# A change to a kernel

A Trainium2 kernel in raw Bass. Each change is traced through the code before it is run; then its result is given, and at the end why.

## The inputs

From the reference program:

~~~python
D_MODEL = 1024
BATCH = 1
SEQ = 256
DEPTH = 2
MIX_WIDTH = D_MODEL
ATTN_WIDTH = MIX_WIDTH // 2
POOL_WIDTH = MIX_WIDTH - ATTN_WIDTH
HEAD_DIM = 64
N_HEADS = ATTN_WIDTH // HEAD_DIM
N_KV_HEADS = 2
GROUP = N_HEADS // N_KV_HEADS
KV_WIDTH = N_KV_HEADS * HEAD_DIM
WINDOW = 128
BLOCK = 128
ROT_DIM = HEAD_DIM // 4
ROPE_THETA = 500000.0
POOL_WINDOWS = (2, 4, 8, 16)
N_POOL_GROUPS = len(POOL_WINDOWS)
POOL_GROUP_WIDTH = POOL_WIDTH // N_POOL_GROUPS
IN_WIDTH = ATTN_WIDTH + 2 * KV_WIDTH + POOL_WIDTH
D_FF = ((int(np.ceil(8 * D_MODEL / 3)) + 255) // 256) * 256
N_MOD = 6
EPS = 1e-6
NEG_INF = -1e30
MLA_HEADS = 4
MLA_NOPE = 128
MLA_ROPE = 64
MLA_V = 128
MLA_Q_RANK = 384
MLA_KV_RANK = 256
MLA_ROPE_BASE = 10000.0
Q_BLOCK = 128
GLA_HEADS = 4
GLA_DK = 32
GLA_DV = 64
GLA_GATE_RANK = 16
GLA_GATE_NORM = 16.0
GLA_CHUNK = 64
RET_HEADS = 4
RET_DK = 32
RET_DV = 64
RET_CHUNK = 64
RET_ROPE_BASE = 10000.0
D_IN = sum(IN_SIZES)
D_FF_2 = 2816
CONV_W = 3
def setup_inputs(seed=0):
    out = dict(first_inputs(seed))
    for name, value in second_inputs(seed + 1).items():
        if name != "x":
            out[name + "_2"] = value
    return out
def setup_inputs(seed=0):
    import zlib
    import numpy as np
    out = dict(_drawn_inputs(seed))
    spreads = {}
    factors = {'g_pre_mix': 3.156,
     'g_pre_ffn': 2.994,
     'mla_q_norm_2': 8.0,
     'mla_kv_norm_2': 4.106,
     'mla_out_norm_2': 4.298,
     'gla_b_gate_2': 8.0,
     'gla_out_norm_2': 8.0,
     'ret_out_norm_2': 8.0,
     'ffn_norm_2': 4.291,
     'ffn_conv_b_2': 6.21,
     'final_norm_2': 2.802}
    for name, (base, spread) in spreads.items():
        noise = np.random.default_rng([zlib.crc32(name.encode()), seed]).standard_normal(out[name].shape)
        drawn = base * np.exp(spread * noise) if base else spread * noise
        out[name] = __import__('jax').numpy.asarray(drawn.astype(out[name].dtype))
    for name, factor in factors.items():
        out[name] = (out[name] * factor).astype(out[name].dtype)
    return out
~~~

## The kernel

This version passes the check below. Parts that the changes do not touch are left out, as marked.

~~~python
from contextlib import ExitStack
import numpy as np
import concourse.bass as bass
from concourse import mybir
F32 = mybir.dt.float32
F32R = mybir.dt.float32r
I32 = mybir.dt.int32
ALU = mybir.AluOpType
ACT = mybir.ActivationFunctionType
AX_X = mybir.AxisListType.X
P = 128
S = 256
D = 1024
KT = D // P
NL = 4
# ... lines 16 to 21 left out
HEAD_DIM = 64
ROT = 16
# ... lines 24 to 30 stand in the diff
    parts, at = [], {}
    def put(name, a):
# ... lines 33 to 98 left out
NVEC = (_n + P - 1) // P
ROWS = {(L, kind, w): n for n, (L, kind, w) in enumerate(
    (L, kind, w) for L in range(2) for w in range(2) for kind in ("shift", "scale", "gate"))}
# ... lines 102 to 110 left out
def ffn_units(L):
    lag = 1 if L < 2 else 2
    units = []
# ... lines 114 to 121 left out
def unit_list():
    units = []
    def add(kind, L, i, *ada):
# ... lines 125 to 133 left out
    for L in range(NL):
# ... lines 135 to 148 left out
UNITS = unit_list()
UNIT_NO = {u[0]: n for n, u in enumerate(UNITS)}
SPLITS = [u[0] for u in UNITS if u[0][0] != "ada"]
SPLIT_NO = {u: n for n, u in enumerate(SPLITS)}
def tiled(w):
    rows, cols = w.shape
# ... lines 155 to 161 left out
    for (kind, L, i), kt, cols in UNITS:
# ... lines 163 to 195 left out
def pack_vectors(a):
    rows = []
# ... lines 198 to 205 left out
    rows = np.concatenate(rows)
    rows = np.concatenate([rows, np.zeros((NVEC * P - len(rows), P), rows.dtype)])
# ... lines 208 to 213 left out
def build(nc, counts, a_x, a_pos, a_const, const_at, a_vec, a_w, a_ink, a_bias, a_norm, a_cnorm, a_sinks, a_gatew, a_poolw, a_c, out):
    ctx = ExitStack()
    with ctx:
# ... lines 217 to 226 left out
        def sig(name, *key, frees=None, by=1):
            s = sem(name)
            so_far[name] += by
            counts.value[(name, *key)] = so_far[name]
            if frees is not None:
                counts.freed_by[frees] = (name, *key)
            return s, by
        def due(name, *key):
            return sem(name), counts.value.get((name, *key), 1)
# ... lines 236 to 249 left out
        in_hi = sb("in_hi", [P, KT, S], F32R)
        in_lo = sb("in_lo", [P, KT, S], F32R)
# ... lines 252 to 255 left out
        bias, crow = shared[:, 0:1280], shared[:, 0:640]
        gates = shared[:, 0:1024].rearrange("p (t s) -> p t s", t=4)
        conv = shared[:, 1024:1536].rearrange("p (b s) -> p b s", b=2)
        rows = sb("rows", [P, 3, D])
        rstd = rows[:, 0, :].rearrange("p (b n) -> p b n", b=2)
# ... lines 261 to 267 left out
        ssq = sb("ssq", [P, 2, 2])
        sbias = sb("sbias", [P, 2, 1])
        tok_rstd = sb("tok_rstd", [P, 2, 2])
# ... lines 271 to 283 left out
        _, gained, scaled, normed, gtok, hid_hi, hid_lo = overlay(
            ("early", 2816, F32), ("gained", D, F32), ("scaled", D, F32), ("normed", D, F32), ("gtok", 1024, F32),
            ("hid_hi", RING * S, F32R), ("hid_lo", RING * S, F32R))
        junk = gtok[:, 0:512]
# ... lines 288 to 315 left out
        def k(name, a=0, b=None):
            lo, hi = (c - (const_late - const_mid if const_at[name][0] >= const_late else 0) for c in const_at[name])
            return const[:, lo + a:(hi if b is None else lo + b)]
# ... lines 319 to 325 left out
        def halves(unit):
            _, kt, cols = UNITS[UNIT_NO[unit]]
# ... lines 328 to 331 left out
        def cols(c):
            return slice(512 * c, 512 * (c + 1))
# ... lines 334 to 344 left out
        def ps(job):
            return psum[bank_of[job]]
        @block.tensor
        def _(pe):
            rotation, turn = [list(range(8))], [0]
            def banks(*numbers):
                rotation[0], turn[0] = list(numbers), 0
# ... lines 352 to 380 left out
            both = (in_hi, in_lo)
            def product(job, unit, src, wait=None, c0=0, n=2, bank=None, between=None):
                w = weights(unit, job)
                kts = UNITS[UNIT_NO[unit]][1]
                b = take(job, bank)
                order = [(i, t) for i in range(n) for t in range(kts)] if wait is None else [(i, t) for t in range(kts) for i in range(n)]
                for i, t in order:
                    if wait is not None and i == 0:
                        wait(t)
                    if between is not None and (i, t) == (1, 0):
                        between()
                    c = c0 + P * i
                    kw = {} if wait is None or n == 1 else {"skip_group_check": True}
# ... lines 394 to 403 stand in the diff
                                 start=(t == 0), stop=(t == kts - 1))
                return done
# ... lines 406 to 410 left out
            def turn_norm(N, T):
                for c in range(2):
                    pe.wait_ge(*due("normed", N, T, c))
                    transposes(("tr", N, T, c), [normed[:, 512 * c + P * i:512 * c + P * (i + 1)] for i in range(4)])
            def mixed_wait(L):
# ... lines 416 to 432 stand in the diff
                    if last:
                        done.then_inc(*sig(*job))
                if T == 1 and not last:
# ... lines 436 to 445 stand in the diff
                if N[0] == "final":
# ... lines 447 to 461 stand in the diff
                for c in range(2):
                    job = ("spread", L, kind, w, c)
                    b = take(job)
                    for i in range(4):
                        t = 4 * c + i
                        last = nc.tensor.matmul(b[:, P * i:P * (i + 1)], modcol[:, ROWS[(L, kind, w)], t:t + 1].to_broadcast([P, P]), k("ident"),
# ... lines 468 to 479 stand in the diff
                return run
            def both_halves(job_of, unit, c0=0, n=256):
                for T in range(2):
                    b = take(job_of(T))
                    tokens(b[:, c0:c0 + n], unit, job_of(1), T, n=n).then_inc(*sig(*job_of(T)))
            def attention_windowed(L):
# ... lines 486 to 535 left out
                else:
# ... lines 537 to 548 left out
                    for T in range(2):
                        tokens(two(ps(("in", 1, T, 2)), 1), ("in", 1, 4), ("in", 1, 1, 2), T).then_inc(*sig("in", 1, T, 2))
                scores_early()
                def turn_prob(n):
                    pe.wait_ge(*due("prob", L, n))
                    p_ = prob[:, n, :]
                    cut = (lambda i: p_[:, 257 * (i // 2) + P * (i % 2):][:, 0:P]) if n < 4 else (lambda i: p_[:, 128 * i + i:][:, 0:P])
                    transposes(("probT", L, n), [cut(i) for i in range(4)])
                banks(0, 1, 4, 6, 5, 7, 4, 6, 5, 7, 4, 6, 5, 7)
                pe.wait_ge(*due("const_mid", 0))
                for i in range(2):
                    pe.wait_ge(*due("tok", L, 1, 2))
                    job = ("pool", L, i)
# ... lines 562 to 595 left out
                    last.then_inc(*sig(*job))
# ... lines 597 to 602 stand in the diff
                banks(0, 3, 6, 7, 2)
# ... lines 604 to 631 left out
                for T in range(2):
                    take(("vm", L, T))
                    tokens(ps(("vm", L, T))[:, :], ("ukv", L, 0), ("vm", L, T), T, src=ckv, c0=512, n=512).then_inc(*sig("vm", L, T))
# ... lines 635 to 714 left out
            def feed_forward(L):
# ... lines 716 to 718 left out
                        b = take(("gu", L, f)) if T == 0 else ps(("gu", L, f))
# ... lines 720 to 735 left out
                if L + 1 == NL:
                    following = None
                elif L + 1 < 2:
                    following = front("in0", ("mix", L + 1), L + 1, [("in", L + 1, 0), ("in", L + 1, 1)])
                else:
                    following = front("z01", ("mix", L + 1), L + 1, [("z", L + 1, 0), ("z", L + 1, 1)])
# ... lines 742 to 784 left out
        def _(pool):
# ... lines 786 to 825 left out
            def scale(N, L, w):
# ... lines 827 to 878 left out
        def _(sc):
# ... lines 880 to 882 left out
            for T, dst in enumerate((scaled, gained)):
                nc.scalar.activation(dst[:, :], x[:, T, :], ACT.Square, accum_out=ssq[:, T, 0:1]).then_inc(*sig("squared", ("mix", 0), T, 0))
            sc.wait_ge(*due("c_in", 0))
            nc.scalar.activation(c_row[:, :], c_row[:, :], ACT.Silu).then_inc(*sig("c_act", 0))
# ... lines 887 to 928 stand in the diff
                    copy(("spread", L, kind, w, c), rows[:, slot, cols(c)], ps(("spread", L, kind, w, c))[:, :], "row", L, kind, w, c)
            def by_tile(bank):
                return bank[:, :].rearrange("p (t s) -> p t s", s=P)
            def copy(job, dst, src, name, *key, frees=True, **kw):
                sc.wait_ge(*due(*job))
                return nc.scalar.activation(dst, src, ACT.Identity, **kw).then_inc(*sig(name, *key, frees=job if frees else None))
            def round_cat(L, tiles):
                for t in tiles:
                    sc.wait_ge(*due("cat_raw", L, t))
                    nc.scalar.activation(in_hi[:, t, :], raw[:, t, :], ACT.Identity).then_inc(*sig("cat_hi", L, t))
            def started():
                sc.preload_act_table_set("natural_log_exp_and_others")
                N = ("mix", 0)
                sc.wait_ge(*due("const_in", 0))
                sc.wait_ge(*due("squared", N, 1, 0))
                r = tok_rstd[:, :, 1]
                nc.scalar.activation(r, ssq[:, :, 0], ACT.Ln, bias=k("eps"), scale=1.0 / D).then_inc(*sig("mean_log", N, 1))
                sc.wait_ge(*due("mean_log", N, 1))
                nc.scalar.activation(r, r, ACT.Exp, scale=-0.5).then_inc(*sig("rstd", N, 1))
                for T in range(2):
                    for c in range(2):
                        copy(("tr", N, T, c), raw[:, 4 * c:4 * c + 4, P * T:P * (T + 1)], by_tile(ps(("tr", N, T, c))), "turned", T, c)
# ... lines 951 to 955 left out
            def attention_windowed(L):
                def qk_in(T, c):
                    dst = qk[:, 0:4, P * T:P * (T + 1)] if c == 0 else qk[:, 4, P * T:P * (T + 1)]
                    src = by_tile(ps(("qkT", L, T, c))) if c == 0 else ps(("qkT", L, T, c))[:, 0:P]
# ... lines 960 to 962 left out
                def exps(n):
                    nh, w = (2, 257) if n < 4 else (4, 129)
                    sc.wait_ge(*due("smax", L, n))
                    for i in range(nh):
                        last = nc.scalar.activation(prob[:, n, w * i:w * i + w], prob[:, n, w * i:w * i + w], ACT.Exp,
                                                    bias=smax[:, n, i:i + 1], scale=-1.0, accum_out=ssum[:, n, i:i + 1])
# ... lines 969 to 979 left out
                def pool_hi():
                    for i in range(2):
                        sc.wait_ge(*due("poolw", L, i))
                        for g in range(2):
                            t = 4 + 2 * i + g
                            last = nc.scalar.activation(in_hi[:, t, :], ps(("poolw", L, i))[:, 256 * g:256 * (g + 1)], ACT.Identity,
                                                        scale=v(f"pool_scale{L}", 2 * i + g))
                        last.then_inc(*sig("pool_hi", L, i))
                if L == 0:
# ... lines 989 to 1010 left out
                    probT_in(2)
# ... lines 1012 to 1018 stand in the diff
                    prepare(("wo", 1, 2))
# ... lines 1020 to 1034 left out
                prepare(("wo", L, 1))
                for jp in range(2):
# ... lines 1037 to 1043 stand in the diff
                    T = job[2]
                    for i, a, b in parts:
                        last = nc.scalar.activation(gtok[:, T, a:b], ps(job)[:, a:b], ACT.Square, accum_out=cssq[:, T, i:i + 1])
                    last.then_inc(*sig("csq", *job))
                def c_root(T):
                    sc.wait_ge(*due("csq", "z01", L, T))
                    nc.scalar.activation(cbias[:, T, :], cssq[:, T, 1:2], ACT.Identity, bias=k("eps"), scale=1.0 / 256)
                    nc.scalar.activation(c_rstd[:, T, 0:1], cssq[:, T, 0:1], ACT.Ln, bias=k("eps"), scale=1.0 / 384).then_inc(*sig("c_log", L, T, 0))
# ... lines 1052 to 1054 left out
                    nc.scalar.activation(c_rstd[:, T, 1:2], cssq[:, T, 2:3], ACT.Ln, bias=cbias[:, T, :], scale=1.0 / 256).then_inc(*sig("c_log", L, T, 1))
                    sc.wait_ge(*due("c_log", L, T, 1))
                    nc.scalar.activation(c_rstd[:, T, :], c_rstd[:, T, :], ACT.Exp, scale=-0.5).then_inc(*sig("c_rstd", L, T))
                def cn(T):
                    s_ = slice(P * T, P * (T + 1))
                    copy(("cT", L, T, 0), cn_hi[:, 0:4, s_], by_tile(ps(("cT", L, T, 0))), "cn_hi", L, T, 0, frees=False)
                    copy(("cT", L, T, 1), cn_hi[:, 4, s_], ps(("cT", L, T, 1))[:, 0:P], "cn_hi", L, T, 1, frees=False)
# ... lines 1062 to 1068 stand in the diff
                c_root(1)
                prepare(("qr", L, 0))
                cn(0)
                sc.wait_ge(*due("gqk", L))
                nc.scalar.activation(gq, ps(("gqk", L))[:, 0:256], ACT.Identity, scale=32.0 ** -0.5)
                nc.scalar.activation(gk, ps(("gqk", L))[:, 256:512], ACT.Identity).then_inc(*sig("gqk_raw", L, frees=("gqk", L)))
# ... lines 1075 to 1087 left out
                def exp(n):
                    nh, w = (2, 256) if n < 2 else (4, 128)
                    sc.wait_ge(*due("smax", L, n))
                    for i in range(nh):
                        last = nc.scalar.activation(prob2[:, n % 2, w * i:w * (i + 1)], prob2[:, n % 2, w * i:w * (i + 1)], ACT.Exp,
                                                    bias=smax[:, n % 2, i:i + 1], scale=-1.0, accum_out=ssum[:, n % 2, i:i + 1])
# ... lines 1094 to 1127 left out
                for m, n in enumerate(order):
                    sc.wait_ge(*due("o_in", L, n))
                    nc.scalar.activation(head_sq[:, m, :], raw[:, 2 * n:2 * n + 2, :], ACT.Square).then_inc(*sig("hsq", L, n))
                prepare(("wo", L, 1))
                for m, n in enumerate(order):
# ... lines 1133 to 1136 left out
                    nc.scalar.activation(rstd[:, m % 2, :], ps(job)[:, :], ACT.Ln, bias=k("eps"), scale=1.0 / (64 if n >= 2 else 128)).then_inc(
                        *sig("head_log", L, n, frees=job))
                    sc.wait_ge(*due("head_log", L, n))
                    nc.scalar.activation(rstd[:, m % 2, :], rstd[:, m % 2, :], ACT.Exp, scale=-0.5).then_inc(*sig("h_rstd", L, n))
                sc.wait_ge(*due("gate", L, 1))
# ... lines 1142 to 1144 left out
                for i in range(2):
                    sc.wait_ge(*due("gate", L, i))
                    nc.scalar.activation(gates[:, 2 * i:2 * i + 2, :].rearrange("p t s -> p (t s)"), ps(("gate", L, i))[:, :], ACT.Silu).then_inc(
                        *sig("gates", L, i, frees=("gate", L, i)))
                sc.preload_act_table_set("natural_log_exp_and_others")
# ... lines 1150 to 1160 stand in the diff
                        sc.wait_ge(*due("hidden", L, f - 2))
                    src = ps(("gu", L, f))[:, 0:256] if L < 2 else conv[:, f % 2, :]
                    nc.scalar.activation(silu[:, f % 2, :], src, ACT.Silu).then_inc(*sig("silu", L, f))
                def conv0(f):
                    sc.wait_ge(*due("gu", L, f))
# ... lines 1166 to 1168 left out
                    nc.scalar.activation(conv[:, f % 2, :], ps(("gu", L, f))[:, 0:256], ACT.Identity, bias=v(f"conv_b{l}", f),
                                         scale=v(f"conv_w{l}", 44 + f)).then_inc(*sig("conv0", L, f))
                def round_hidden(f):
                    sc.wait_ge(*due("hidden", L, f))
                    if f >= RING:
                        sc.wait_ge(*due("used", ("wd", L, (f - RING) // 2)))
# ... lines 1175 to 1181 stand in the diff
                                conv0(early)
                            silu_of(early)
                            round_hidden(early)
                    if kind == "gu":
# ... lines 1186 to 1193 left out
                        else:
                            silu_of(f)
                            if f + 2 < FT:
                                prepare(nxt, (0,))
                                round_hidden(f)
                                prepare(nxt, (1,))
                            else:
                                round_hidden(f)
# ... lines 1202 to 1221 stand in the diff
            def step(ins):
                steps[0] += 1
# ... lines 1224 to 1228 left out
                taken[0] += 1
            def lo(unit, parts=(0, 1)):
# ... lines 1231 to 1237 stand in the diff
                    ve.wait_ge(*due("hi_w", unit, i))
                    nc.vector.tensor_tensor(lo_w[:, m % NSPLIT, cut], raw_view(unit)[:, cut], hi_w[:, m % NSPLIT, cut].bitcast(F32),
                                            ALU.subtract).then_inc(*sig("lo_w", unit, i))
            def ada_tile(l, n, f):
# ... lines 1242 to 1247 left out
                return ins.then_inc(*sig(*(("ada", unit) if f == 1 else ("ada_first", unit))))
            def ada(l, n):
                unit = ("ada", l, n)
                for f in range(2):
                    ada_tile(l, n, f)
                if n % 4 == 3 and not (l == 0 and n < 8):
                    ve.wait_ge(*due("ada", unit))
                    g = n // 4
                    kind, w_ = ("shift", "scale", "gate")[g % 3], g // 3
                    mod_column(l, kind, w_, 8 * g, 0, 8, modcol[:, ROWS[(l, kind, w_)], :]).then_inc(*sig("modcol", l, kind, w_))
            def mod_column(l, kind, w, at, a, b, dst):
                m, c = mods[:, l, at + a:at + b], v(f"ada_b{l}", at + a, b - a)
                g = v(f"g_{'post' if kind == 'gate' else 'pre'}_{'mix' if w == 0 else 'ffn'}{l}", a, b - a)
                add = nc.vector.tensor_tensor(dst, m, c, ALU.add)
                if kind == "shift":
                    return add
                step(add)
                if kind == "gate":
                    return nc.vector.tensor_tensor(dst, dst, g, ALU.mult)
                return nc.vector.scalar_tensor_tensor(dst, dst, 1.0, g, ALU.add, ALU.mult)
# ... lines 1268 to 1296 stand in the diff
                for c in range(2):
                    dst = final[:, T, cols(c)] if N[0] == "final" else normed[:, cols(c)]
                    if T == 1 and N[0] != "final":
                        ve.wait_ge(*due("tr", N, 0, c))
                    if N == ("mix", 0):
                        ins = nc.vector.tensor_scalar(dst, x[:, T, cols(c)], r, None, ALU.mult)
                    elif modulated(N):
                        ve.wait_ge(*due("scaled", N, T, c))
                        if N[0] == "ffn":
                            ve.wait_ge(*due("row", N[1], "shift", 1, c))
                        else:
                            ve.wait_ge(*due("row2", N[1], "shift", 0))
                        ins = nc.vector.scalar_tensor_tensor(dst, scaled[:, cols(c)], r, rows[:, 2, cols(c)], ALU.mult, ALU.add)
                    else:
                        row, _ = norm_row(N)
                        ve.wait_ge(*due("row2" if N[0] == "ffn" else "row1", "norm", N))
                        ins = nc.vector.scalar_tensor_tensor(dst, x[:, T, cols(c)], r, row[:, cols(c)], ALU.mult, ALU.mult)
# ... lines 1314 to 1337 stand in the diff
                    nc.vector.tensor_tensor(in_lo[:, t, :], raw[:, t, :], in_hi[:, t, :].bitcast(F32), ALU.subtract).then_inc(
                        *sig("cat_lo", L, t))
            def softmax(L, n, nh, w, w1, scale, mask, buf, bufs):
# ... lines 1341 to 1345 left out
                nc.vector.scalar_tensor_tensor(pr[:, :, 0:w], ps(job)[:, 0:nh * w].rearrange("p (h k) -> p h k", h=nh), -scale,
                                               bcast(mask, nh), ALU.mult, ALU.add).then_inc(*sig("scored", L, n, frees=job))
# ... lines 1348 to 1355 left out
            def rotate(q, rot, cos, sin, n, name, *key, frees):
# ... lines 1357 to 1361 left out
                nc.vector.tensor_tensor(q, q, tmp[:, 0:w], ALU.add).then_inc(*sig(name, *key, frees=frees))
                ve.wait_ge(*due(name, *key))
            def started():
                ve.wait_ge(*due("c_act", 0))
                ada_tile(0, 4, 0)
                N = ("mix", 0)
# ... lines 1368 to 1370 left out
                nc.vector.tensor_copy(vcol[:, :], ps(("vec",))[:, 0:NVEC * P]).then_inc(*sig("vcol", 0, frees=("vec",)))
                scale, shift = (modcol[:, ROWS[(0, kind, 0)], :] for kind in ("scale", "shift"))
# ... lines 1373 to 1414 left out
            def attention_windowed(L):
# ... lines 1416 to 1441 left out
                if L == 0:
# ... lines 1443 to 1476 left out
                    lo(("wo", 0, 1))
                    ada(0, 12)
                    ada(0, 13)
                else:
# ... lines 1481 to 1488 stand in the diff
                    evacuate(1, 1, 1)
                    lo(("wo", 1, 2))
# ... lines 1491 to 1507 left out
                    behind(("wo", 1, 3))
                    lo(("wo", 1, 0))
# ... lines 1510 to 1515 stand in the diff
                    z01, z2 = ps(("z01", L, T)), ps(("z2", L, T))
                    ve.wait_ge(*due("c_rstd", L, T))
                    for a, b, src, i in ((0, 384, z01[:, 0:384], 0), (384, 512, z01[:, 384:512], 1), (512, 640, z2[:, 0:P], 1)):
                        nc.vector.scalar_tensor_tensor(ctok[:, a:b], src, c_rstd[:, T, i:i + 1], crow[:, a:b], ALU.mult, ALU.mult)
# ... lines 1520 to 1525 left out
                    nc.vector.tensor_tensor(ctok[:, 640:768].rearrange("p (o n) -> p o n", o=2), bcast(tmp[:, 0:64], 2), bcast(tmp[:, 64:128], 2),
                                            ALU.add).then_inc(*sig("ctok", L, T))
                    counts.freed_by[("z01", L, T)] = counts.freed_by[("z2", L, T)] = ("ctok", L, T)
                def turned(T):
                    s_ = slice(P * T, P * (T + 1))
                    ve.wait_ge(*due("cn_hi", L, T, 0))
                    nc.vector.tensor_tensor(cn_lo[:, 0:4, s_], by_tile(ps(("cT", L, T, 0))[:, :]), cn_hi[:, 0:4, s_].bitcast(F32), ALU.subtract).then_inc(
                        *sig("cn_lo", L, T, 0, frees=("cT", L, T, 0)))
                    b = ps(("cT", L, T, 1))
                    ve.wait_ge(*due("glr_in", L, T))
                    nc.vector.tensor_tensor(cn_lo[:, 4, s_], b[:, 0:P], cn_hi[:, 4, s_].bitcast(F32), ALU.subtract).then_inc(*sig("cn_lo", L, T, 1))
# ... lines 1537 to 1543 stand in the diff
                ve.wait_ge(*due("crow_in", L))
# ... lines 1545 to 1567 left out
                nc.vector.tensor_scalar(lsum, ps(("ggate", L))[:, 0:256], v(f"gla_b{l}"), None, ALU.add).then_inc(*sig("ggate_in", L, frees=("ggate", L)))
# ... lines 1569 to 1597 left out
                for hd in range(4):
                    ve.wait_ge(*due("gscore", L, hd))
                    nc.vector.tensor_tensor(attT[:, hd, 0:256], ps(("gscore", L, hd))[:, 0:256], k("glamask"), ALU.mult)
                    nc.vector.tensor_tensor(attT[:, hd, 256:384], ps(("gscore", L, hd))[:, 256:384], k("glamask", 0, P),
                                            ALU.mult).then_inc(*sig("gatt", L, hd, frees=("gscore", L, hd)))
# ... lines 1603 to 1621 left out
                        nc.vector.tensor_tensor(raw[:, t, :], raw[:, t, :], gates[:, t - 4, :], ALU.mult).then_inc(*sig("cat_raw", L, t))
# ... lines 1623 to 1634 stand in the diff
                    step(nc.vector.scalar_tensor_tensor(c[:, 1:S], a[:, 0:S - 1], v(f"conv_w{l}", 22 + f), c[:, 1:S], ALU.mult, ALU.add))
                    nc.vector.scalar_tensor_tensor(c[:, 2:S], a[:, 0:S - 2], v(f"conv_w{l}", f), c[:, 2:S],
                                                   ALU.mult, ALU.add).then_inc(*sig("conv", L, f))
                def gate_hidden(f):
# ... lines 1639 to 1641 left out
                    nc.vector.tensor_tensor(hidden[:, f % 2, :], silu[:, f % 2, :], ps(("gu", L, f))[:, 256:512], ALU.mult).then_inc(
                        *sig("hidden", L, f, frees=("gu", L, f)))
                def rest_of_hidden(f):
                    ve.wait_ge(*due("hid_hi", L, f))
                    nc.vector.tensor_tensor(hid_lo[:, f % RING, :], hidden[:, f % 2, :], hid_hi[:, f % RING, :].bitcast(F32), ALU.subtract).then_inc(
# ... lines 1647 to 1653 stand in the diff
                                convolve(early)
# ... lines 1655 to 1657 left out
                    if kind == "gu":
# ... lines 1659 to 1666 left out
                        else:
                            gate_hidden(f)
                            if not late:
                                lo(nxt, (0,))
                            rest_of_hidden(f)
                            lo(nxt, (0, 1) if late else (1,))
                    elif nxt is not None:
# ... lines 1674 to 1691 stand in the diff
    a = {n: np.asarray(v) for n, v in inputs.items()}
# ... lines 1693 to 1706 left out
        "c": np.ascontiguousarray(a["c"]),
# ... lines 1708 to 1714 stand in the diff
              t["c_norm_rows"], t["sink_rows"], t["gate_w"], t["pool_w"], t["c"], out)
    r = run(nc, [arrays], core_ids=[0])
    got = r.results[0]["out_t"]
    return got.transpose(1, 0, 2).reshape(1, S, D)
~~~

## The check

Each version is built for the chip and then run in the instruction-level simulator with its race detector on. The run must end, and the outputs must be finite and agree with the reference within bounds. A version can fail by a data race, a semaphore race, a deadlock, NaN or inf, wrong values, a read of memory that it has not written, or a refusal by the build. The simulator fills memory that was never written with NaN and refuses most reads of bytes that still belong to an earlier tile. The race detector takes semaphore waits and drains, with what follows from them, as order. Queue order serves between TensorE's matmuls and transposes, except in the row-tile case below; on another engine it does not order a compute instruction's write after an earlier compute instruction's read, whatever the distance. It also counts as data races, when nothing orders them, two engines on one PSUM bank and 32-partition quadrant, reads included; two matmuls from different row tiles of one tiling mode into one bank and quadrant; and two Pool instructions in which different Q7 cores both read or both write the same 16 partitions, the cores being counted from each operand's start partition. A wait on an engine's compute instruction covers its earlier compute instructions. Most reads of SBUF or PSUM bytes last written under another tensor's name are refused, padding included.

## Change 1, to the kernel above

~~~diff
--- before.py
+++ after.py
@@ -24,7 +24,7 @@
 POOLS = (2, 4, 8, 16)
 SLOT = 2048
 NRAW = 4
-NSPLIT = 3
+NSPLIT = 4
 RING = 6
 PAIRED = [h for j in range(4) for h in (j, j + 4)]
 def const_table():
@@ -394,10 +394,12 @@
                     done = exact(two(b, i), [v_[:, t, c:c + P] for v_ in w], [v_[:, t, :] for v_ in src],
                                  start=(t == 0 and (i == 0 or wait is None)), stop=(t == kts - 1), **kw)
                 return done.then_inc(*sig(*job))
-            def tokens(o, unit, job, T, src=both, c0=0, n=256, wait=None):
+            def tokens(o, unit, job, T, src=both, c0=0, n=256, wait=None, between=None):
                 w = weights(unit, job)
                 kts = UNITS[UNIT_NO[unit]][1]
                 for t in range(kts):
+                    if between is not None and t == kts // 2:
+                        between()
                     if wait is not None:
                         wait(t)
                     done = exact(o, [half(v_[:, t, :], T) for v_ in src], [v_[:, t, c0:c0 + n] for v_ in w],
@@ -416,17 +418,17 @@
                 return (lambda t: pe.wait_ge(*due("cat_lo", L, t))), (lambda t: t), both
             def down_wait(L):
                 return (lambda t: pe.wait_ge(*due("hid_lo", L, t))), (lambda t: t % RING), (hid_hi, hid_lo)
-            def into_y(L, w, unit, T, first=False, last=False, before_second=None):
+            def into_y(L, w, unit, T, first=False, last=False, before_last=None):
                 wait, slot, src = (mixed_wait, down_wait)[w](L)
                 wt = weights(unit, ("y", L, w, T, 1) if last else ("used", unit))
                 for c in range(2):
-                    if c and before_second is not None:
-                        before_second()
                     job = ("y", L, w, T, c)
                     if first:
                         take(job, 4 * w + 2 * T + c)
                     for n in range(2):
                         t = 2 * unit[2] + n
+                        if (c, n) == (1, 1) and before_last is not None:
+                            before_last()
                         wait(t)
                         done = exact(ps(job)[:, :], [half(v_[:, slot(t), :], T) for v_ in src], [v_[:, n, cols(c)] for v_ in wt],
                                      start=(first and n == 0), stop=(last and n == 1))
@@ -436,10 +438,9 @@
                     done.then_inc(*sig("used", unit))
             def ending(L, w, one, other, front):
                 N = after(L, w)
-                spreads = L < 2 and w == 0
                 into_y(L, w, one, 0)
                 into_y(L, w, other, 0, last=True)
-                if spreads:
+                if (L, w) == (0, 0):
                     banks(4, 5, 6, 7)
                     spread_row(L, "scale", 1)
                 into_y(L, w, one, 1)
@@ -447,15 +448,13 @@
                     into_y(L, w, other, 1, last=True)
                     return
                 banks(*((4, 5, 6, 7) if w == 0 else (0, 1, 2, 3)))
-                if L >= 2:
-                    into_y(L, w, other, 1, last=True, before_second=lambda: turn_norm(N, 0))
+                if (L, w) == (0, 0):
+                    into_y(L, w, other, 1, last=True)
+                    spread_row(L, "shift", 1)
+                    turn_norm(N, 0)
                 else:
-                    into_y(L, w, other, 1, last=True)
-                    if spreads:
-                        spread_row(L, "shift", 1)
-                    turn_norm(N, 0)
-                front(0)
-                turn_norm(N, 1)
+                    into_y(L, w, other, 1, last=True, before_last=lambda: turn_norm(N, 0))
+                front(0, between=lambda: turn_norm(N, 1))
                 front(1)
             def spread_row(L, kind, w):
                 pe.wait_ge(*due("modcol", L, kind, w))
@@ -468,12 +467,12 @@
                                                 start=True, stop=True)
                     last.then_inc(*sig(*job))
             def front(name, N, L, units):
-                def run(T):
+                def run(T, between=None):
                     job = (name, L, T)
                     b = take(job)
                     for i, u in enumerate(units):
                         done = tokens(two(b, i), u, ("used", u) if i == 0 else (name, L, 1), T,
-                                      wait=lambda t: pe.wait_ge(*due("in_lo", N, T, t // 4)))
+                                      wait=lambda t: pe.wait_ge(*due("in_lo", N, T, t // 4)), between=between if i == 1 else None)
                         if i == 0 and T == 1:
                             done.then_inc(*sig("used", u))
                     done.then_inc(*sig(*job))
@@ -597,6 +596,9 @@
                 for jp in range(2):
                     attention(jp)
                 spread_row(L, "gate", 0)
+                if L == 1:
+                    spread_row(L, "scale", 1)
+                    spread_row(L, "shift", 1)
             def attention_mixed(L):
                 banks(4, 5, 6, 7)
                 both_halves(lambda T: ("z2", L, T), ("z", L, 2), n=208)
@@ -887,42 +889,66 @@
             def prepare(unit, parts=(0, 1)):
                 m = SPLIT_NO[unit]
                 sc.wait_ge(*due(f"raw_w{UNIT_NO[unit] % NRAW}", unit))
-                if m < NSPLIT:
+                if m < 3:
                     sc.wait_ge(*due("ink_used", (1, 3, 3)[m]))
-                else:
+                if m >= NSPLIT:
                     sc.wait_ge(*due(*counts.last_use.get(SPLITS[m - NSPLIT], ("none",))))
                 for i in parts:
                     cut = halves(unit)[i]
                     nc.scalar.activation(hi_w[:, m % NSPLIT, cut], raw_view(unit)[:, cut], ACT.Identity).then_inc(*sig("hi_w", unit, i))
-            def root(name, key, T, i, wait, src):
-                for c in range(2):
-                    sc.wait_ge(*wait(c))
-                    nc.scalar.activation(junk[:, :], src(c), ACT.Square, accum_out=ssq[:, T, c:c + 1]).then_inc(*sig("squared", *key, T, c))
-                    if c == 0:
-                        sc.wait_ge(*due("squared", *key, T, 0))
-                        nc.scalar.activation(sbias[:, T, :], ssq[:, T, 0:1], ACT.Identity, bias=k("eps"), scale=1.0 / D).then_inc(*sig("sbias", *key, T))
+            def squares(key, T, c, wait, src):
+                sc.wait_ge(*wait)
+                nc.scalar.activation(junk[:, :], src, ACT.Square, accum_out=ssq[:, T, c:c + 1]).then_inc(*sig("squared", *key, T, c))
+                if c == 0:
+                    sc.wait_ge(*due("squared", *key, T, 0))
+                    nc.scalar.activation(sbias[:, T, :], ssq[:, T, 0:1], ACT.Identity, bias=k("eps"), scale=1.0 / D).then_inc(*sig("sbias", *key, T))
+            def root(name, key, T, i):
                 sc.wait_ge(*due("sbias", *key, T))
                 sc.wait_ge(*due("squared", *key, T, 1))
                 r = tok_rstd[:, T, i:i + 1]
                 nc.scalar.activation(r, ssq[:, T, 1:2], ACT.Ln, bias=sbias[:, T, :], scale=1.0 / D).then_inc(*sig("mean_log", *key, T))
                 sc.wait_ge(*due("mean_log", *key, T))
                 nc.scalar.activation(r, r, ACT.Exp, scale=-0.5).then_inc(*sig(name, *key, T))
-            def chain(L, w, T, following):
+            def boundary(L, w, units):
                 N = after(L, w)
-                if L < 2:
-                    root("rstd_post", (L, w), T, 0, lambda c: due("y", L, w, T, c), lambda c: ps(("y", L, w, T, c))[:, :])
-                spreads = L < 2 and (w, T) == (0, 0)
-                if spreads:
-                    row_in(L, "scale", 1)
-                root("rstd", (N,), T, 1, lambda c: due("x", L, w, T, c), lambda c: x[:, T, cols(c)])
-                if following is None:
+                def y_squares(T, c):
+                    if L < 2:
+                        squares((L, w), T, c, due("y", L, w, T, c), ps(("y", L, w, T, c))[:, :])
+                def y_root(T):
+                    if L < 2:
+                        root("rstd_post", (L, w), T, 0)
+                def x_root(T):
+                    for c in range(2):
+                        squares((N,), T, c, due("x", L, w, T, c), x[:, T, cols(c)])
+                    root("rstd", (N,), T, 1)
+                def rounded(T, c):
+                    copy(("tr", N, T, c), in_hi[:, 4 * c:4 * c + 4, P * T:P * (T + 1)], by_tile(ps(("tr", N, T, c))), "in_hi", N, T, c, frees=False)
+                y_squares(0, 0)
+                y_squares(0, 1)
+                y_root(0)
+                if (L, w) == (0, 0):
+                    row_in(0, "scale", 1)
+                x_root(0)
+                if not units:
+                    x_root(1)
                     return
-                prepare(following, (0,))
-                if spreads:
-                    row_in(L, "shift", 1)
-                for c in range(2):
-                    copy(("tr", N, T, c), in_hi[:, 4 * c:4 * c + 4, P * T:P * (T + 1)], by_tile(ps(("tr", N, T, c))), "in_hi", N, T, c, frees=False)
-                prepare(following, (1,))
+                prepare(units[0], (0,))
+                y_squares(1, 0)
+                if (L, w) == (0, 0):
+                    y_squares(1, 1)
+                    row_in(0, "shift", 1)
+                    rounded(0, 0)
+                    rounded(0, 1)
+                else:
+                    rounded(0, 0)
+                    rounded(0, 1)
+                    y_squares(1, 1)
+                y_root(1)
+                x_root(1)
+                prepare(units[0], (1,))
+                rounded(1, 0)
+                rounded(1, 1)
+                prepare(units[1])
             def row_in(L, kind, w):
                 slot = ("gate", "scale", "shift").index(kind)
                 for c in range(2):
@@ -1012,7 +1038,6 @@
                     shares(5)
                     probT_in(3)
                 else:
-                    prepare(("in", 1, 3))
                     prepare(("in", 1, 4))
                     for T in range(2):
                         qk_in(T, 0)
@@ -1037,7 +1062,11 @@
                     sc.wait_ge(*due("attn", L, jp))
                     nc.scalar.activation(in_hi[:, 2 * jp:2 * jp + 2, :], ps(("attn", L, jp))[:, :], ACT.Identity).then_inc(*sig("attn_hi", L, jp))
                 row_in(L, "gate", 0)
+                if L == 1:
+                    row_in(L, "scale", 1)
+                    row_in(L, "shift", 1)
                 prepare(("gu", L, 0))
+                prepare(("gu", L, 1))
             def attention_mixed(L):
                 def squares(job, parts):
                     sc.wait_ge(*due(*job))
@@ -1062,7 +1091,6 @@
                     copy(("cT", L, T, 1), glr[:, s_], ps(("cT", L, T, 1))[0:16, 2 * P:3 * P], "glr_in", L, T, frees=False)
                 flat = lambda ap: ap.rearrange("p t s -> p (t s)")
                 squares(("z01", L, 0), ((0, 0, 384), (1, 384, 512)))
-                prepare(("gqk", L, 0))
                 squares(("z01", L, 1), ((0, 0, 384), (1, 384, 512)))
                 prepare(("rqk", L, 0))
                 c_root(0)
@@ -1150,11 +1178,12 @@
                 round_cat(L, (6, 7, 4, 5))
                 prepare(("wo", L, 2))
                 prepare(("gu", L, 0))
+                prepare(("gu", L, 1))
             def feed_forward(L):
                 units = ffn_units(L) + following[L]
                 for T in range(2):
                     copy(("gt", L, T), gtok[:, T, :], ps(("gt", L, T))[:, :], "gtok", L, T)
-                    prepare(units[3 + T])
+                    prepare(units[4 + T])
                 def silu_of(f):
                     sc.wait_ge(*due(*(("gu", L, f) if L < 2 else ("conv", L, f))))
                     if f >= 2:
@@ -1175,7 +1204,7 @@
                     nc.scalar.activation(hid_hi[:, f % RING, :], hidden[:, f % 2, :], ACT.Identity).then_inc(*sig("hid_hi", L, f))
                 for p in range(2, len(ffn_units(L)) - 2):
                     kind, _, f = units[p]
-                    nxt = units[p + 3] if p + 3 < len(units) else None
+                    nxt = units[p + 4] if p + 4 < len(units) else None
                     if p == 2:
                         for early in range(2):
                             if L >= 2:
@@ -1202,20 +1231,19 @@
                                 prepare(nxt)
                     elif nxt is not None:
                         prepare(nxt)
-            following = {L: [("in", 1, i) for i in range(3)] if L == 0 else [("z", L + 1, i) for i in range(3)] if L + 1 < NL else [] for L in range(NL)}
+            following = {L: [("in", 1, i) for i in range(4)] if L == 0 else [("z", L + 1, i) for i in range(3)] + [("gqk", L + 1, 0)] if L + 1 < NL else []
+                         for L in range(NL)}
             started()
             for L in range(NL):
                 if L < 2:
                     attention_windowed(L)
                 else:
                     attention_mixed(L)
-                for T in range(2):
-                    chain(L, 0, T, ("gu", L, 1 + T))
+                boundary(L, 0, [("gu", L, 2), ("gu", L, 3)])
                 sc.preload_act_table_set("silu_and_others")
                 feed_forward(L)
                 sc.preload_act_table_set("natural_log_exp_and_others")
-                for T in range(2):
-                    chain(L, 1, T, following[L][1 + T] if L + 1 < NL else None)
+                boundary(L, 1, following[L][2:])
         @block.vector
         def _(ve):
             steps = [0]
@@ -1231,7 +1259,7 @@
                 m = SPLIT_NO[unit]
                 if 0 in parts:
                     in_turn(unit)
-                if m < NSPLIT:
+                if m < 3:
                     ve.wait_ge(*(due("ink_used", 5) if m == 0 else due("in", 0, 1, 2)))
                 for i in parts:
                     cut = halves(unit)[i]
@@ -1268,29 +1296,31 @@
             def behind(unit):
                 for n in ADA_AFTER.get(unit, ()):
                     ada(*n)
+            def gain(L, w, T, c):
+                if L >= 2:
+                    return
+                if w == 0:
+                    ve.wait_ge(*due("row", L, "gate", 0, c))
+                else:
+                    ve.wait_ge(*due("row0", L, "gate", 1))
+                job = ("y", L, w, T, c)
+                ve.wait_ge(*due("squared", L, w, T, c))
+                if T == 1:
+                    ve.wait_ge(*due("x", L, w, 0, c))
+                nc.vector.tensor_tensor(gained[:, cols(c)], ps(job)[:, :], rows[:, 0, cols(c)], ALU.mult).then_inc(*sig("gained", *job))
             def residual(L, w, T):
-                if L >= 2:
-                    for c in range(2):
-                        job = ("y", L, w, T, c)
-                        ve.wait_ge(*due(*job))
-                        nc.vector.tensor_tensor(x[:, T, cols(c)], x[:, T, cols(c)], ps(job)[:, :], ALU.add).then_inc(*sig("x", *job[1:], frees=job))
-                    return
-                if w == 1:
-                    ve.wait_ge(*due("row0", L, "gate", 1))
-                for c in range(2):
-                    if w == 0:
-                        ve.wait_ge(*due("row", L, "gate", 0, c))
-                    job = ("y", L, w, T, c)
-                    ve.wait_ge(*due("squared", L, w, T, c))
-                    if T == 1:
-                        ve.wait_ge(*due("x", L, w, 0, c))
-                    nc.vector.tensor_tensor(gained[:, cols(c)], ps(job)[:, :], rows[:, 0, cols(c)], ALU.mult).then_inc(*sig("gained", *job))
-                ve.wait_ge(*due("rstd_post", L, w, T))
+                if L < 2:
+                    ve.wait_ge(*due("rstd_post", L, w, T))
                 for c in range(2):
                     job = ("y", L, w, T, c)
-                    ve.wait_ge(*due("gained", *job))
-                    nc.vector.scalar_tensor_tensor(x[:, T, cols(c)], gained[:, cols(c)], tok_rstd[:, T, 0:1], x[:, T, cols(c)], ALU.mult, ALU.add).then_inc(
-                        *sig("x", *job[1:], frees=job))
+                    here = x[:, T, cols(c)]
+                    if L >= 2:
+                        ve.wait_ge(*due(*job))
+                        nc.vector.tensor_tensor(here, here, ps(job)[:, :], ALU.add).then_inc(*sig("x", *job[1:], frees=job))
+                    else:
+                        ve.wait_ge(*due("gained", *job))
+                        nc.vector.scalar_tensor_tensor(here, gained[:, cols(c)], tok_rstd[:, T, 0:1], here, ALU.mult, ALU.add).then_inc(
+                            *sig("x", *job[1:], frees=job))
             def norm(N, T):
                 ve.wait_ge(*due("rstd", N, 1 if N == ("mix", 0) else T))
                 r = tok_rstd[:, T, 1:2]
@@ -1314,24 +1344,39 @@
                     ins.then_inc(*sig("normed", N, T, c))
             def by_tile(ap):
                 return ap.rearrange("p (t s) -> p t s", s=P)
-            def chain(L, w, T, following):
+            def boundary(L, w, units):
                 N = after(L, w)
-                residual(L, w, T)
-                if (L, w, T) == (0, 0, 0):
-                    ada(0, 14)
-                    ada(0, 15)
-                    lo(("gu", 0, 0))
-                norm(N, T)
-                if following is None:
-                    return
-                lo(following, (0,))
-                for c in range(2):
+                def rest(T, c):
                     ve.wait_ge(*due("in_hi", N, T, c))
                     s_ = slice(P * T, P * (T + 1))
                     nc.vector.tensor_tensor(in_lo[:, 4 * c:4 * c + 4, s_], by_tile(ps(("tr", N, T, c))[:, :]), in_hi[:, 4 * c:4 * c + 4, s_].bitcast(F32),
                                             ALU.subtract).then_inc(*sig("in_lo", N, T, c, frees=("tr", N, T, c)))
-                lo(following, (1,))
-                behind(following)
+                gain(L, w, 0, 0)
+                gain(L, w, 0, 1)
+                residual(L, w, 0)
+                if (L, w) == (0, 0):
+                    ada(0, 14)
+                    ada(0, 15)
+                    lo(("gu", 0, 0))
+                    lo(("gu", 0, 1))
+                norm(N, 0)
+                if not units:
+                    residual(L, w, 1)
+                    norm(N, 1)
+                    return
+                lo(units[0], (0,))
+                gain(L, w, 1, 0)
+                rest(0, 0)
+                rest(0, 1)
+                gain(L, w, 1, 1)
+                residual(L, w, 1)
+                norm(N, 1)
+                lo(units[0], (1,))
+                rest(1, 0)
+                rest(1, 1)
+                behind(units[0])
+                lo(units[1])
+                behind(units[1])
             def cat_lo(L, tiles):
                 for t in tiles:
                     ve.wait_ge(*due("cat_hi", L, t))
@@ -1481,8 +1526,6 @@
                     ve.wait_ge(*due("bias_in", 1))
                     evacuate(1, 0, 0)
                     evacuate(1, 1, 0)
-                    lo(("in", 1, 3))
-                    behind(("in", 1, 3))
                     lo(("in", 1, 4))
                     behind(("in", 1, 4))
                     evacuate(1, 0, 1)
@@ -1510,6 +1553,7 @@
                     attn_lo()
                     lo(("wo", 1, 1))
                     lo(("gu", 1, 0))
+                    lo(("gu", 1, 1))
             def attention_mixed(L):
                 l = L % 2
                 def latents(T):
@@ -1537,7 +1581,6 @@
                     for i in range(2):
                         last = nc.vector.tensor_scalar(kr2[:, i, s_], b[:, P:2 * P], k("ones64", 127 * i, 127 * i + 1), None, ALU.mult)
                     last.then_inc(*sig("kr2", L, T, frees=("cT", L, T, 1)))
-                lo(("gqk", L, 0))
                 lo(("rqk", L, 0))
                 if L == 2:
                     ve.wait_ge(*due("const_late", 0))
@@ -1623,12 +1666,13 @@
                 cat_lo(L, (6, 7, 4, 5))
                 lo(("wo", L, 2))
                 lo(("gu", L, 0))
+                lo(("gu", L, 1))
             def feed_forward(L):
                 l = L % 2
                 units = ffn_units(L) + following[L]
                 for T in range(2):
-                    lo(units[3 + T])
-                    behind(units[3 + T])
+                    lo(units[4 + T])
+                    behind(units[4 + T])
                 def convolve(f):
                     ve.wait_ge(*due("conv0", L, f))
                     a, c = ps(("gu", L, f))[:, 0:256], conv[:, f % 2, :]
@@ -1647,7 +1691,7 @@
                         *sig("hid_lo", L, f))
                 for p in range(2, len(ffn_units(L)) - 2):
                     kind, _, f = units[p]
-                    nxt = units[p + 3] if p + 3 < len(units) else None
+                    nxt = units[p + 4] if p + 4 < len(units) else None
                     if p == 2:
                         for early in range(2):
                             if L >= 2:
@@ -1674,18 +1718,17 @@
                         lo(nxt)
                     if nxt is not None:
                         behind(nxt)
-            following = {L: [("in", 1, i) for i in range(3)] if L == 0 else [("z", L + 1, i) for i in range(3)] if L + 1 < NL else [] for L in range(NL)}
+            following = {L: [("in", 1, i) for i in range(4)] if L == 0 else [("z", L + 1, i) for i in range(3)] + [("gqk", L + 1, 0)] if L + 1 < NL else []
+                         for L in range(NL)}
             started()
             for L in range(NL):
                 if L < 2:
                     attention_windowed(L)
                 else:
                     attention_mixed(L)
-                for T in range(2):
-                    chain(L, 0, T, ("gu", L, 1 + T))
+                boundary(L, 0, [("gu", L, 2), ("gu", L, 3)])
                 feed_forward(L)
-                for T in range(2):
-                    chain(L, 1, T, following[L][1 + T] if L + 1 < NL else None)
+                boundary(L, 1, following[L][2:])
 def kernel(**inputs):
     import concourse.bacc as bacc
     from concourse.bass_utils import run_bass_kernel_spmd as run
@@ -1708,7 +1751,7 @@
     }
     counts = Counts()
     for _ in range(2):
-        nc = bacc.Bacc("TRN2", target_bir_lowering=False, num_devices=1)
+        nc = bacc.Bacc("TRN2", target_bir_lowering=False, num_devices=1, dynamic_dma_scratch_size=2048)
         t = {n: nc.dram_tensor(n, v.shape, mybir.dt.from_np(v.dtype), kind="ExternalInput").ap() for n, v in arrays.items()}
         out = nc.dram_tensor("out_t", (P, 2, D), F32, kind="ExternalOutput").ap()
         build(nc, counts, t["x_t"], t["positions"], t["const_table"], const_at, t["vectors"], t["weights"], t["ink_w"], t["bias_rows"], t["norm_rows"],
~~~

### Trace

1. The diff in order.
- `NSPLIT` 3→4: slots of `hi_w`, `lo_w`.
- `tokens` gains `between`, called at `t == kts // 2`.
- `into_y` calls `before_last` at `(c, n) == (1, 1)`.
- `ending` turns T=0 inside the last `into_y` and T=1 inside `front(0)`, except that (0,0) turns T=0 afterwards.
- PE and ACT in layer 1 spread and copy scale and shift at attention's end.
- ACT `root`/`chain` become `squares`, `root`, `boundary` (junk, ssq, sbias).
- `prepare`/`lo` use `m < 3`, `m >= NSPLIT`.
- Preparation moves one unit earlier: `gu 1`, `in 1 3`, `gqk`, `units[4+T]`, `p+4`.
- DVE gets `gain`, `residual`, `boundary`.
- The DMA scratch becomes 2048.

2. Split slots. Units m=0,1,2 keep their ink waits. Is m=3 unguarded? Its slot is 3, with no earlier split unit; m=4 returns to slot 0 and waits for the last use of m=0. Old m=3 reused slot 0 and needed a wait; new m=3 does not. Any overlay of ink on these buffers lies in left-out lines. The retained constant 3 matches the three former slots.

3. Unit coverage. The FFN loop stops at `len(ffn_units(L)) - 3`, so `p + 4` ends at index len+1, which is following[1]. `boundary(L, 1, following[L][2:])` supplies indices 2 and 3. At the start, 0 and 1 are prepared in attention, 2 and 3 in the boundary, 4 and 5 by `units[4 + T]`, and p=2 gives 6. Is units[3] `gu 3`? The body of `ffn_units` is left out. The loop omits the last two units, which must be the two down units of `ending`. A lag of one pair gives gu0..gu3, wd0 and ends with wd9, wd10; a lag of one tile would put gu21 among the last two. The pair reading fits, as does `RING = 6` with `(f - RING) // 2`. No unit is missed or repeated.

4. Reuse by numbers. At w=0 the sequence is wo a,b,c,d,gu0,gu1,gu2,gu3. gu1 reuses b, gu2 reuses c (`one`), gu3 reuses d (`other`). gu1 is prepared before the boundary, and b is consumed before `ending`. gu2 waits for `into_y(L, w, one, 1)`, issued without needing T=0's norm. gu3 is prepared after `rounded(1, 1)`, when `other` is finished. At w=1, in2 and in3 reuse wd9 and wd10 likewise. `rqk` takes z0's slot after `front(1)`. No cycle.

5. Raw ring in layer 0. With the ada 12 to 15 calls before gu0, gu0 follows ada12 and gu1 follows ada13 in the four slots; both ada are consumed before DVE's boundary. gu2 follows ada14, which DVE performs after `residual(0)`; ACT asks for gu2 only after `x_root(0)`. The exact list is left out, but this order gives no circle.

6. Does the early turn deadlock? PE before y(1,1)'s last product waits `normed` T=0. DVE reaches `norm(N, 0)` with only T=0 results. ACT waits y(1,0) in `y_squares(1, 0)`, which PE signalled when c=0 ended. ACT then waits tr(N,0), supplied before y(1,1) completes, and only afterwards waits y(1,1). In (0,0) ACT instead waits y(1,1), copies shift, then rounds; PE finishes y, spreads shift, then turns. The two orders agree.

7. The second turn: front(0), i=1, t=4 waits normed T=1. DVE has already done `rest(0, 0)` and `rest(0, 1)`, so front(0)'s first products can run. `gain(1, 1)` needs squared(1,1), which follows ACT's rounded(0,1). Then x, x_root(1), norm(1), tr(1). None needs front(0) to complete. `gu 1` low weights were made before the boundary, so i=1 is not blocked.

8. Banks. At w=0, rotation 4–7: tr T0 takes 4,5, front0 takes 6, tr T1 takes 7 and 4, front1 takes 5. Bank 4 is freed by in_lo(N,0,0), bank 5 by in_lo(N,0,1), both before norm(1). In (0,0): shift 4,5; tr 6,7; front0 4; tr1 5,6; front1 7; all freed early. The open front group has its own bank, so transposes leave its written bits alone; the Trainium skill's PSUM page confines a start's clear to the bank and quadrants written. At w=1 the banks are 0–3 against y in 4–7.

9. Does rounding overwrite mixed input still in use? `rounded(0, c)` writes only columns 0:128 of `in_hi`; the remaining y product reads `half(..., 1)`. T=0 reads precede tr(N,0) on TensorE and its wait covers them. `rounded(1, c)` waits tr(N,1), issued after all y products. `in_lo` follows the same waits. Closed.

10. ACT scratch. junk is rewritten by each Square: c=0 is waited by the sbias step, c=1 by root before the next family. y_squares(1,1) follows y_squares(1,0), whose completion was waited. The sbias[T] rewrite in x_root waits x, which waits rstd_post, after the Ln reader. ssq columns for T=0 and T=1 are disjoint. Closed.

11. DVE split. `gain` keeps the row, squared and T=1 x waits; `residual` keeps rstd_post and gained. The gained[c] rewrite waits x(0,c), its reader. For L>=2 `residual` waits y itself. The PSUM reads of a y bank by ACT and DVE are ordered by squared.

12. Layer 1 rows. The modcol values were needed by the old ending before DVE's boundary could supply behind-lists, so they exist by attention's end. Slots 1 and 2 were read by the mix norm, whose results feed the attention. The rotation banks are freed by ACT's copies in the same gate, scale, shift order. The six spread jobs over five banks meet an earlier gate bank already copied. Closed on printed lines.

13. Does losing `behind(("gu", L, 1))` drop an ada? The old chain called it; now gu1 has only `lo`. `ADA_AFTER` is left out. gu0 also had no `behind`, so an empty entry for gu1 is possible but not shown. An omitted ada would break the turn or leave modcol missing.

14. Space. hi_w and lo_w each add 2048×4 = 8192 bytes, 16384 together; the scratch falls from 16384 to 2048, giving back 14336. Net growth is 2048 bytes per partition. The base total cannot be formed. Whether Pool issues DMAs needing more scratch is left out.

15. No printed fault stands. Remaining risks are gu1's ada list and the allocator total. The riskiest new access is the T=0 rounding during y's last product, closed by `half(v_[:, slot(t), :], T)` with T=1 and the tr wait. The forecast is a pass.

Verdict before the run: it passes the check (chance of passing: 72 in 100).

### Result

The version deadlocked.

~~~text
DeadlockException: Deadlock detected!
simulate(): machine quiescent with 45 timeline(s) still parked — deadlock:
  core 0 I-10447: parked on SemWait { wait: SyncWait { sync_type: semaphore, id: 137, ant_name: Some("spread"), wait_mode: sem_ge_imm, wait_value: Some(9), wait_reg: None }, receive_overhead_ns: 8 }
  core 0 I-12956: parked on SemWait { wait: SyncWait { sync_type: semaphore, id: 220, ant_name: Some("hi_w"), wait_mode: sem_ge_imm, wait_value: Some(93), wait_reg: None }, receive_overhead_ns: 7 }
  core 0 I-2614: parked on SemWait { wait: SyncWait { sync_type: semaphore, id: 143, ant_name: Some("x"), wait_mode: sem_ge_imm, wait_value: Some(9), wait_reg: None }, receive_overhead_ns: 29 }
[cut]
~~~

## Trying a fix

Each boundary signals `x` four times, so `x` 9 is layer 1's first residual, y(1,0,0,0). Six `spread` counts come from layer 0 and two from layer 1's gate, so 9 is scale, c=0. Matching `hi_w` 93 to `("gu", 1, 0)` likely follows. Step 12 takes attention_mixed's five-bank list; the printed list here has fourteen entries. The gate likely used its last two, so scale takes bank 0. `4 * w + 2 * T + c` gave bank 0 to that y, so PE waits for `x`, ACT for `spread` before `prepare(("gu", L, 0))`, and DVE for `hi_w` before `residual`. The message is cut and names no engines. The added spreads set it off. The repair must name banks outside y's 0 to 3, keeping the early spreads.

~~~diff
--- before.py
+++ after.py
@@ -598,4 +598,5 @@
                 spread_row(L, "gate", 0)
                 if L == 1:
+                    banks(4, 6, 5, 7)
                     spread_row(L, "scale", 1)
                     spread_row(L, "shift", 1)
~~~

The four added spreads stay in banks 4, 6, 5 and 7, whose holders are freed by attention's own reads of them and the gate's row copies, none needing a residual. `ending` then restarts at 4 to 7 as before. The modcol wait stands before `take`, so PE had passed it for scale. Remaining risks are left-out readers of `rows` slots 1 and 2, an ada list on `gu 1`, and later faults that this stop hid; the allocator total passed the build. Chance of passing: 77 in 100.

The patched version passed the check.

The run confirms that moving the added spreads off y's banks removes the deadlock; the patched version was not run on a chip. The patch cures the fault and gives up nothing of the change: the layer 1 spreads stay early. That the gate took the list's last two entries was a guess at left-out lines, as was what frees banks 4 and 6. Passing explicit banks to `take` in `spread_row` is another place to mend.

## Why change 1 failed

A bank is retaken once its last job is freed; the body of `take` is left out, but `counts.freed_by` and the wait on `x` fit this. A wait for that freeing is unsatisfiable when it depends on later work of the same queue, so a chip would hang too. Before the change the scale spread stood in `ending`, after `banks(4, 5, 6, 7)`.

The trace in hindsight. Step 12 failed: "the six spread jobs over five banks meet an earlier gate bank already copied". The wrap of the fourteen-entry list was not counted. The same step's claim that the rotation banks are freed by ACT's copies is false for bank 0, which signal `x` frees, so its "Closed on printed lines" and step 15's "No printed fault stands" fall with it.

The printed code shows the danger. Every `into_y` call in `ending` omits `first`, so the y sums are opened earlier, and for w=0 they sit in banks 0 to 3. The list keeps to 4 to 7 after its two leading entries.

Two sentences of step 7 do not hold in (0, 0), though neither was the fault. There `lo(("gu", 0, 1))` stands inside DVE's `boundary`, before `norm(N, 0)`, so the `gu 1` low weights were not made before the boundary; and `y_squares(1, 1)` comes before `rounded(0, 0)`, so squared(1,1) does not follow `rounded(0, 1)`. Step 8 checked only the rotations of `ending`. Step 13's worry about `behind` for gu1 was not the fault: the patched version passes without that call. Step 14's space worry did not stop the build.

To carry over. When jobs are moved under another `banks(...)` list, count the jobs taken since that list was set. For each new job, including after the wrap, check that the bank's holder is freed by something that does not depend on later work of the same queue.
